# A change to a kernel

A Trainium2 kernel in raw Bass. Each change is traced through the code before it is run; then its result is given, and at the end why.

## The inputs

From the reference program:

~~~python
D_MODEL = 1024
BATCH = 1
SEQ = 2048
DEPTH = 1
DEC_BATCH = 8
DEC_SEQ = 16
PAST_LEN = 4096
CHUNK = 64
POOL_WINDOWS = (2, 4, 8, 16)
POOL_PAST = max(POOL_WINDOWS) - 1
POOL_WIDTH = D_MODEL // 4
POOL_GROUP = POOL_WIDTH // len(POOL_WINDOWS)
CONV_WIDTH = 3 * D_MODEL // 8
CONV_K = 31
SCONV_WIDTH = D_MODEL - POOL_WIDTH - CONV_WIDTH
SCONV_K = 3
MIX_WIDTH = POOL_WIDTH + CONV_WIDTH + SCONV_WIDTH
IN_WIDTH = POOL_WIDTH + 2 * CONV_WIDTH + 3 * SCONV_WIDTH
D_FF = -(-8 * D_MODEL // (3 * 256)) * 256
EPS = 1e-6
kernel_name = 'hybrid_pool_conv_streaming_step'
_drawn_inputs = setup_inputs
def setup_inputs(seed: int = 0) -> dict:
    key = jax.random.key(seed)
    ks = jax.random.split(key, 25)
    f32 = jnp.float32
    def nrm(k, shape, s):
        return jax.random.normal(k, shape, f32) * s
    D = D_MODEL
    return {
        'x_prompt': nrm(ks[0], (BATCH, SEQ, D), 1.0),
        'x_sample': nrm(ks[1], (DEC_BATCH, DEC_SEQ, D), 1.0),
        'c_prompt': nrm(ks[2], (BATCH, D), 1.0),
        'c_sample': nrm(ks[3], (DEC_BATCH, D), 1.0),
        'state_pool': nrm(ks[4], (DEPTH, DEC_BATCH, POOL_PAST, POOL_WIDTH), 1.0),
        'state_conv': nrm(ks[5], (DEPTH, DEC_BATCH, CONV_K - 1, CONV_WIDTH), 0.5),
        'state_sconv': nrm(ks[6], (DEPTH, DEC_BATCH, SCONV_K - 1, SCONV_WIDTH), 1.0),
        'w_ada': nrm(ks[7], (DEPTH, D, 6 * D), 0.5 * D ** -0.5),
        'b_ada': nrm(ks[8], (DEPTH, 6 * D), 0.02),
        'g_pre_mix': 1.0 + nrm(ks[9], (DEPTH, D), 0.05),
        'g_post_mix': 1.0 + nrm(ks[10], (DEPTH, D), 0.05),
        'g_pre_ffn': 1.0 + nrm(ks[11], (DEPTH, D), 0.05),
        'g_post_ffn': 1.0 + nrm(ks[12], (DEPTH, D), 0.05),
        'w_in': nrm(ks[13], (DEPTH, D, IN_WIDTH), D ** -0.5),
        'w_pool': nrm(ks[14], (DEPTH, len(POOL_WINDOWS), POOL_GROUP, POOL_GROUP), POOL_GROUP ** -0.5),
        's_pool': 1.0 + nrm(ks[15], (DEPTH, POOL_WIDTH), 0.05),
        'w_dw': nrm(ks[16], (DEPTH, CONV_K, CONV_WIDTH), CONV_K ** -0.5),
        'b_dw': nrm(ks[17], (DEPTH, CONV_WIDTH), 0.02),
        'ln_g': 1.0 + nrm(ks[18], (DEPTH, CONV_WIDTH), 0.05),
        'ln_b': nrm(ks[19], (DEPTH, CONV_WIDTH), 0.02),
        'w_sc': nrm(ks[20], (DEPTH, SCONV_K, SCONV_WIDTH), SCONV_K ** -0.5),
        'w_out': nrm(ks[21], (DEPTH, MIX_WIDTH, D), MIX_WIDTH ** -0.5),
        'w_gate': nrm(ks[22], (DEPTH, D, D_FF), D ** -0.5),
        'w_up': nrm(ks[23], (DEPTH, D, D_FF), D ** -0.5),
        'w_down': nrm(ks[24], (DEPTH, D_FF, D), D_FF ** -0.5),
    }
def setup_inputs(seed=0):
    import zlib
    import numpy as np
    out = dict(_drawn_inputs(seed))
    spreads = {}
    factors = {'g_post_mix': 3.474,
     'g_pre_ffn': 2.9,
     'g_post_ffn': 4.042,
     's_pool': 7.748,
     'b_dw': 8.0,
     'ln_g': 7.315,
     'ln_b': 37.401}
    for name, (base, spread) in spreads.items():
        noise = np.random.default_rng([zlib.crc32(name.encode()), seed]).standard_normal(out[name].shape)
        drawn = base * np.exp(spread * noise) if base else spread * noise
        out[name] = __import__('jax').numpy.asarray(drawn.astype(out[name].dtype))
    for name, factor in factors.items():
        out[name] = (out[name] * factor).astype(out[name].dtype)
    return out
~~~

## The kernel

This version passes the check below. Parts that the changes do not touch are left out, as marked.

~~~python
from contextlib import ExitStack
import concourse.bass as bass
from concourse import mybir
F32 = mybir.dt.float32
F32R = mybir.dt.float32r
BF16 = mybir.dt.bfloat16
ALU = mybir.AluOpType
ACT = mybir.ActivationFunctionType
P = 128
D = 1024
KD = D // P
T_SAMPLE, T_PROMPT = 128, 2048
SEQS, STEPS = 8, 16
TILES = (T_SAMPLE + T_PROMPT) // P
TB = 3
NT = [2, 3, 3, 3, 3, 3]
NB = len(NT)
T0 = [sum(NT[:b]) for b in range(NB)]
assert sum(NT) == TILES
N = TB * P
EPS = 1e-6
ROWS = 1 + SEQS
MOD_K = ROWS + 1
WINDOWS = (2, 4, 8, 16)
PAST = max(WINDOWS) - 1
NPOOL, NCONV, NSC = 2, 3, 3
TAPS, STAPS = 31, 3
HIST, SHIST = TAPS - 1, STAPS - 1
NMIX = NPOOL + NCONV + NSC
FF = 2816
NF = FF // P
ORDER = [("h", 0), ("c", 0), ("b", 0), ("a", 0), ("g", 0), ("a", 1), ("g", 1), ("h", 1), ("c", 1),
         ("b", 1), ("a", 2), ("g", 2), ("h", 2), ("c", 2), ("b", 2), ("x", 0), ("x", 1)]
NIN = len(ORDER)
SLOT = {"a": 0, "g": 3, "h": 6, "c": 9, "b": 12}
COL0 = {"x": 0, "a": 256, "g": 640, "h": 1024, "b": 1408, "c": 1792}
Y = [("h", 0), ("g", 0), ("g", 1), ("h", 1), ("h", 2), ("a", 0), ("a", 1), ("a", 2)]
Y_ROW = {"g": 0, "a": NPOOL, "h": NPOOL + NCONV}
HIGH = {("h", 0): ("c", 0), ("h", 1): ("c", 1), ("h", 2): ("c", 2),
        ("a", 0): ("b", 1), ("a", 1): ("b", 2), ("a", 2): ("b", 0)}
NY1 = NPOOL + NSC
RING = 6
LEAD = 4
ADA_FIRST, ADA_ALL = 2 * KD, 6 * KD
STREAM = [("ada", n) for n in range(ADA_FIRST)]
for j_ in range(NIN):
    STREAM.append(("in", 0, j_))
    if j_ < NIN - 1:
        STREAM += [("ada", ADA_FIRST + 2 * j_ + i_) for i_ in range(2)]
for c_ in range(NB):
    STREAM += [("out", c_, k_) for k_ in range(NMIX)]
    if c_ + 1 < NB:
        STREAM += [("in", c_ + 1, j_) for j_ in range(NIN)]
    if c_:
        STREAM += [("dn", c_ - 1, k_) for k_ in range(NF)]
    STREAM += [("gu", c_, m_, i_) for m_ in range(NF) for i_ in range(2)]
STREAM += [("dn", NB - 1, k_) for k_ in range(NF)]
TOTAL = len(STREAM)
UNIT = {key: n for n, key in enumerate(STREAM)}
SPLITS = []
for key_ in STREAM:
    SPLITS.append((SPLITS[-1] if SPLITS else 0) + (key_[0] != "ada"))
NORMS = [("M", 0), ("M", 1), ("F", 0)]
RES = [("mix", 0)]
for c_ in range(1, NB):
    if c_ + 1 < NB:
        NORMS.append(("M", c_ + 1))
    NORMS.append(("F", c_))
    RES += [("mix", c_), ("ffn", c_ - 1)]
RES.append(("ffn", NB - 1))
CHUNKS_AFTER = {0: [0, 1], 1: [2], 2: [3], 3: [4], 4: [5], 5: [6], 6: [7]}
STATS_AT = [14, 8, 8, 8, 8]
IN_PROJ = [None, (5, 5), (5, 3), (5, 3), (5, 3), (5, 3)]
IN_DOWN = 3
IN_GATE_UP = 5
HEAD, HEAD_FIRST = 8, 12
C_ID, C_EPS, C_NHALF = 0, P, P + TB
C_END = C_NHALF + TB
E_ONES, E_SELP, E_SELS, E_CNT = 0, P, 2 * P, 3 * P
E_END = E_CNT + NPOOL * PAST
Q_G1, Q_G2, Q_SP, Q_WDW, Q_BDW, Q_LG, Q_LB, Q_WSC = 0, 8, 16, 18, 18 + 93, 114, 117, 120
Q_END = Q_WSC + 9
class Steps:
    def __init__(self, sem):
        self.sem, self.n = sem, 0
    def step(self, instruction):
        instruction.then_inc(self.sem, 1)
        self.n += 1
        return self.n
def norm(kind, b):
    return NORMS.index((kind, b))
def tiles_before_norm(q):
    return sum(NT[b] for _, b in NORMS[:q])
def loads_before_norm(q):
    return sum(NT[b] for kind, b in NORMS[:q] if kind == "M")
def tiles_before_res(r):
    return sum(NT[b] for _, b in RES[:r])
def tile_order(r):
    kind, b = RES[r]
    return [0, 1] if NT[b] == 2 else [0, 1, 2] if kind == "mix" else [2, 0, 1]
def res_tile(r, t):
    return tiles_before_res(r) + tile_order(r).index(t) + 1
def res_all(r):
    return tiles_before_res(r + 1)
def evac_count(b, j):
    return NIN * b + j + 1
def ff_count(b, m):
    return NF * b + m + 1
def stage(b, i):
    return 4 * b + i + 1
def build(nc, x_all, c_all, consts, consts_a, cols, gpost, b_ada, w_ada, w_mix, w_pool, w_gu, w_dn,
          st_pool, st_conv, st_sconv, y_all, o_pool_p, o_conv_p, o_sconv_p,
          o_pool_s, o_conv_s, o_sconv_s, x1_all):
    ctx = ExitStack()
    with ctx:
        def sb(name, shape, dt=F32, scope=ctx):
            return scope.enter_context(nc.sbuf_tensor(name, shape, dt))
        def sem(name):
            return ctx.enter_context(nc.semaphore(name))
        con = sb("con", [P, C_END])
        con_a = sb("con_a", [P, E_END])
        col = sb("col", [P, Q_END])
        shsc = sb("shsc", [P, 4, KD, ROWS])
        gate1 = sb("gate1", [P, D])
        gate2 = sb("gate2", [P, D])
        gate2_first = sb("gate2_first", [P, D])
        whi = sb("whi", [P, RING, D], F32R)
        h_hi = sb("h_hi", [P, KD, N], F32R)
        h_lo = sb("h_lo", [P, KD, N], F32R)
        h_f = sb("h_f", [P, 2, N])
        xt = sb("xt", [P, TB, D])
        xr = sb("xr", [P, TB, D])
        junk = sb("junk", [P, D], BF16)
        ssq_x = sb("ssq_x", [P, TB])
        rstd_x = sb("rstd_x", [P, TB])
        ssq_m = sb("ssq_m", [P, TB])
        rstd_m = sb("rstd_m", [P, TB])
        w_pl = sb("w_pl", [P, NPOOL, P])
        xa = sb("xa", [P, NPOOL, PAST + N])
        u = sb("u", [P, NCONV, HIST + N])
        su = sb("su", [P, NSC, SHIST + N])
        s_buf = sb("s_buf", [P, 2, N])
        with ExitStack() as under:
            raw = sb("raw", [P, RING, D], scope=under)
        wlo = sb("wlo", [P, RING, D], F32R)
        with ExitStack() as under:
            pr = sb("pr", [P, 15, N], scope=under)
        y_pr = sb("y_pr", [P, 15, N], F32R)
        with ExitStack() as under:
            wsum = sb("wsum", [P, 2, PAST + N], scope=under)
        y_ws = sb("y_ws", [P, 2, PAST + N], F32R)
        with ExitStack() as under:
            mod = sb("mod", [MOD_K, 6 * D], scope=under)
            xa_s = sb("xa_s", [P, NPOOL, SEQS, PAST + STEPS], scope=under)
            u_s = sb("u_s", [P, NCONV, SEQS, HIST + STEPS], scope=under)
            su_s = sb("su_s", [P, NSC, SEQS, SHIST + STEPS], scope=under)
            c_sb = sb("c_sb", [P, KD, ROWS], scope=under)
        g_f = sb("g_f", [P, NF, N])
        with ExitStack() as under:
            c_s = sb("c_s", [P, KD, P], scope=under)
            gate1_first = sb("gate1_first", [P, D], scope=under)
        G_RING = 3
        g_hi = sb("g_hi", [P, G_RING, N], F32R)
        g_lo = sb("g_lo", [P, G_RING, N], F32R)
        ps = ctx.enter_context(nc.psum_tensor("ps", [P, 8, 512], F32))
        ident = con[:, C_ID:C_ID + P]
        eps = con[:, C_EPS:C_EPS + 1]
        ones = con_a[:, E_ONES:E_ONES + P]
        c_landed = sem("c_landed")
        const_landed = sem("const_landed")
        gpost_landed = sem("gpost_landed")
        bias_landed = sem("bias_landed")
        state_landed = sem("state_landed")
        w_pool_landed = sem("w_pool_landed")
        w_landed = [sem(f"w_landed{i}") for i in range(RING)]
        x_landed = sem("x_landed")
        res_landed = sem("res_landed")
        stored = sem("stored")
        states_stored = sem("states_stored")
        pad_zeroed = sem("pad_zeroed")
        w_pool_zeroed = sem("w_pool_zeroed")
        hist_zeroed = sem("hist_zeroed")
        c_ready = sem("c_ready")
        ada_read = sem("ada_read")
        cols_full = sem("cols_full")
        mod_ready = sem("mod_ready")
        gates_full = sem("gates_full")
        gates_made = sem("gates_made")
        w_hi = sem("w_hi")
        w_lo = sem("w_lo")
        w_used = sem("w_used")
        x_ssq = sem("x_ssq")
        x_rstd = sem("x_rstd")
        xn_ready = sem("xn_ready")
        t_full = sem("t_full")
        t_read = sem("t_read")
        sample_mod = sem("sample_mod")
        h_hi_ready = sem("h_hi_ready")
        h_lo_ready = sem("h_lo_ready")
        evac_done = sem("evac_done")
        z_ready = sem("z_ready")
        pooled_ready = sem("pooled_ready")
        yc_ready = sem("yc_ready")
        stage_full = sem("stage_full")
        stage_read = sem("stage_read")
        zc_ready = sem("zc_ready")
        zsq_ready = sem("zsq_ready")
        seed_ready = sem("seed_ready")
        zn_ready = sem("zn_ready")
        yb_ready = sem("yb_ready")
        y_hi_ready = sem("y_hi_ready")
        y_lo_ready = sem("y_lo_ready")
        mix_ssq = sem("mix_ssq")
        mix_rstd = sem("mix_rstd")
        res_tiles = sem("res_tiles")
        silu_ready = sem("silu_ready")
        g_ready = sem("g_ready")
        g_hi_ready = sem("g_hi_ready")
        g_lo_ready = sem("g_lo_ready")
        act_step = sem("act_step")
        vec_step = sem("vec_step")
        pool_step = sem("pool_step")
        x_v = x_all.rearrange("(n p) d -> p n d", p=P)
        x1_v = x1_all.rearrange("(n p) d -> p n d", p=P)
        y_v = y_all.rearrange("(n p) d -> p n d", p=P)
        def landed(n):
            return 16 * (n // RING + 1)
        def chan(ap):
            return ap.rearrange("p (k m) -> p k m", k=KD)
        def pslot(kind, j):
            return pr[:, SLOT[kind] + j, :]
        def y_low(i):
            kind, j = Y[i]
            return y_pr[:, SLOT[kind] + j, :]
        def y_high(i):
            if Y[i][0] == "g":
                return y_ws[:, Y[i][1], 0:N]
            kind, j = HIGH[Y[i]]
            return y_pr[:, SLOT[kind] + j, :]
        def mix_ps(t):
            return ps[:, 2 + 2 * t:4 + 2 * t, :].rearrange("p a n -> p (a n)")
        def gu_bank(m, i):
            return (6 if m % 2 else 0) + i
        block = ctx.enter_context(nc.Block())
        @block.sync
        def _(sp):
            def source(n):
                key = STREAM[n]
                if key[0] == "ada":
                    return w_ada[key[1]]
                if key[0] == "in":
                    return w_mix[key[2]]
                if key[0] == "out":
                    return w_mix[NIN + key[2]]
                if key[0] == "gu":
                    return w_gu[2 * key[2] + key[3]]
                return w_dn[key[2]]
            def load(*key):
                n = UNIT[key]
                if n >= RING:
                    sp.wait_ge(w_used, n - RING + 1)
                sp.dma_start(raw[:, n % RING, :], source(n)).then_inc(w_landed[n % RING], 16)
            def load_x(b):
                for t in range(NT[b]):
                    sp.dma_start(xt[:, t, :], x_v[:, T0[b] + t, :]).then_inc(x_landed, 16)
            def load_res(src, b):
                for t in range(NT[b]):
                    sp.dma_start(xr[:, t, :], src[:, T0[b] + t, :]).then_inc(res_landed, 16)
            def store(dst, kind, b):
                sp.wait_ge(res_tiles, res_all(RES.index((kind, b))))
                sp.dma_start(dst[:, T0[b]:T0[b] + NT[b], :], xr[:, 0:NT[b], :]).then_inc(stored, 16)
            def wait_stored(kind, b):
                sp.wait_ge(stored, 16 * (RES.index((kind, b)) + 1))
            sp.dma_start(c_sb[:, :, :], c_all).then_inc(c_landed, 16)
            for n in range(3):
                load("ada", n)
            load_x(0)
            sp.dma_start(con[:, :], consts).then_inc(const_landed, 16)
            sp.dma_start(con_a[:, :], consts_a).then_inc(const_landed, 16)
            sp.dma_start(col[:, :], cols).then_inc(const_landed, 16)
            sp.dma_start(mod[ROWS:MOD_K, :], b_ada).then_inc(bias_landed, 16)
            for n in range(3, ADA_FIRST):
                load("ada", n)
            for j in range(NIN):
                load("in", 0, j)
                if j < NIN - 1:
                    for i in range(2):
                        load("ada", ADA_FIRST + 2 * j + i)
                if j == 0:
                    for c in range(NPOOL):
                        sp.dma_start(xa_s[:, c, :, 0:PAST], st_pool[:, c]).then_inc(state_landed, 16)
                    for c in range(NCONV):
                        sp.dma_start(u_s[:, c, :, 0:HIST], st_conv[:, c]).then_inc(state_landed, 16)
                    for c in range(NSC):
                        sp.dma_start(su_s[:, c, :, 0:SHIST], st_sconv[:, c]).then_inc(state_landed, 16)
                if j == 4:
                    sp.wait_ge(t_full, KD)
                    load_x(1)
                if j == 6:
                    sp.wait_ge(w_pool_zeroed, 1)
                    for g in range(len(WINDOWS)):
                        h = 64 * (g % 2)
                        sp.dma_start(w_pl[h:h + 64, g // 2, h:h + 64], w_pool[g]).then_inc(w_pool_landed, 16)
                if j == 8:
                    for i, dst in enumerate((gate1, gate2)):
                        sp.dma_start(dst[:, :], gpost[i:i + 1, :].to_broadcast([P, D])).then_inc(gpost_landed, 16)
                if j == 10:
                    load_res(x_v, 0)
            def store_states(last):
                b = NB - 1 if last else 0
                sp.wait_ge(z_ready, NCONV * (b + 1))
                sp.wait_ge(pooled_ready, NPOOL * (b + 1))
                sp.wait_ge(yc_ready, NSC * (b + 1))
                n = NT[b] * P
                for c in range(NPOOL):
                    src, dst = (xa[:, c, n:n + PAST], o_pool_p) if last else (xa_s[:, c, :, STEPS:], o_pool_s)
                    sp.dma_start(dst[:, c], src).then_inc(states_stored, 16)
                for j in range(NCONV):
                    src, dst = (u[:, j, n:n + HIST], o_conv_p) if last else (u_s[:, j, :, STEPS:], o_conv_s)
                    sp.dma_start(dst[:, j], src).then_inc(states_stored, 16)
                for j in range(NSC):
                    src, dst = (su[:, j, n:n + SHIST], o_sconv_p) if last else (su_s[:, j, :, STEPS:], o_sconv_s)
                    sp.dma_start(dst[:, j], src).then_inc(states_stored, 16)
            for c in range(NB):
                for k in range(NMIX):
                    load("out", c, k)
                if c + 1 < NB:
                    for j in range(NIN):
                        load("in", c + 1, j)
                        if c == 0 and j == 4:
                            store_states(False)
                        if j == 12:
                            store(x1_v, "mix", c)
                        if j == 15 and c:
                            wait_stored("mix", c)
                            sp.wait_ge(xn_ready, norm("F", c) + 1)
                            load_res(x1_v, c - 1)
                if c:
                    for k in range(NF):
                        load("dn", c - 1, k)
                        if c == NB - 1 and k == 11:
                            store(x1_v, "mix", c)
                        if c == NB - 1 and k == 14:
                            wait_stored("mix", c)
                            sp.wait_ge(xn_ready, norm("F", c) + 1)
                            load_res(x1_v, c - 1)
                for m in range(NF):
                    for i in range(2):
                        load("gu", c, m, i)
                    if m == 4 and c + 2 < NB:
                        sp.wait_ge(t_full, KD * (norm("F", c) + 1))
                        load_x(c + 2)
                    if m == 7 and c:
                        store(y_v, "ffn", c - 1)
                    if m == 9:
                        if c:
                            wait_stored("ffn", c - 1)
                        else:
                            wait_stored("mix", 0)
                            sp.wait_ge(xn_ready, norm("F", 0) + 1)
                        load_res(*((x_v, c + 1) if c + 1 < NB else (x1_v, c)))
                    if m == 15 and c == NB - 2:
                        store_states(True)
            for k in range(NF):
                load("dn", NB - 1, k)
            r = RES.index(("ffn", NB - 1))
            for t in tile_order(r):
                sp.wait_ge(res_tiles, res_tile(r, t))
                sp.dma_start(y_v[:, T0[NB - 1] + t, :], xr[:, t, :]).then_inc(stored, 16)
            sp.wait_ge(states_stored, 16 * 2 * NMIX)
            sp.wait_ge(stored, 16 * (len(RES) - 1 + TB))
        @block.tensor
        def _(pe):
            def mm(out, lhsT, rhs, start, stop):
                return nc.tensor.matmul(out, lhsT, rhs, start=start, stop=stop, skip_group_check=True)
            def wait_split(n):
                pe.wait_ge(w_lo, SPLITS[n])
            def ada_unit(i):
                n, g, k = UNIT["ada", i], i // KD, i % KD
                pair = (0, 1, 0, 1, 2, 0)[g]
                pe.wait_ge(w_landed[n % RING], landed(n))
                for h in range(2):
                    w = slice(512 * h, 512 * h + 512)
                    last = mm(ps[:, 2 + 2 * pair + h, :], c_s[:, k, :], raw[:, n % RING, w], k == 0, k == KD - 1)
                last.then_inc(w_used, 1)
            def ada_columns(first, bank):
                for i in range(2):
                    for k in range(KD):
                        c0, o = (first + i) * D + k * P, (i * KD + k) * MOD_K
                        last = nc.tensor.transpose(ps[:, bank, o:o + MOD_K], mod[:, c0:c0 + P], ident[0:MOD_K, 0:MOD_K])
                last.then_inc(cols_full, 1)
            def gate_rows(i, bank):
                g, e = ((2, E_SELS), (2, E_SELP), (5, E_SELS), (5, E_SELP))[i]
                for h in range(2):
                    c0 = g * D + 512 * h
                    last = mm(ps[:, bank + h, :], con_a[0:MOD_K, e:e + P], mod[:, c0:c0 + 512], True, True)
                last.then_inc(gates_full, 1)
            def transposes(q, k):
                if k == 0:
                    pe.wait_ge(xn_ready, q + 1)
                if k >= 2:
                    pe.wait_ge(t_read, KD * q + k - 1)
                for t in range(NT[NORMS[q][1]]):
                    last = nc.tensor.transpose(ps[:, k % 2, t * P:(t + 1) * P], xt[:, t, k * P:(k + 1) * P], ident)
                last.then_inc(t_full, 1)
            def by_columns(n, out, q, w, wait_h):
                s = n % RING
                w_h, w_l = chan(whi[:, s, :]), chan(wlo[:, s, :])
                for k in range(KD):
                    if wait_h:
                        pe.wait_ge(h_lo_ready, KD * q + k + 1)
                    mm(out, w_h[:, k, :], h_hi[:, k, 0:w], k == 0, False)
                    mm(out, w_h[:, k, :], h_lo[:, k, 0:w], False, False)
                    last = mm(out, w_l[:, k, :], h_hi[:, k, 0:w], False, k == KD - 1)
                last.then_inc(w_used, 1)
            def project(b, j):
                n, q, w = UNIT["in", b, j], norm("M", b), NT[b] * P
                if j >= 2:
                    pe.wait_ge(evac_done, evac_count(b, j - 2))
                else:
                    pe.wait_ge(t_read, KD * q + KD - 1 + j)
                wait_split(n)
                by_columns(n, ps[:, j % 2, 0:w], q, w, j == 0)
            def by_rows(n, high, low, first, end, nt, r, ff=None):
                s = n % RING
                for t in range(nt):
                    if first and r is not None and t < NT[RES[r][1]]:
                        pe.wait_ge(res_tiles, res_tile(r, t))
                    if first and ff is not None and t == TB - 1:
                        pe.wait_ge(silu_ready, ff_count(ff, NF - 1))
                        pe.wait_ge(g_ready, ff_count(ff, NF - 1))
                    c = slice(t * P, (t + 1) * P)
                    for st, mv, one, two in ((high, whi, first, False), (high, wlo, False, False),
                                             (low, whi, False, end)):
                        for h in range(2):
                            w = slice(512 * h, 512 * h + 512)
                            last = mm(ps[:, 2 + 2 * t + h, :], st[:, c], mv[:, s, w], one, two)
                last.then_inc(w_used, 1)
            def mix_out(c, k):
                n, r = UNIT["out", c, k], RES.index(("mix", c))
                pe.wait_ge(y_lo_ready, NMIX * c + k + 1)
                if k == 0 and c == 0:
                    pe.wait_ge(gates_made, 4)
                wait_split(n)
                by_rows(n, y_high(k), y_low(k), k == 0, k == NMIX - 1, NT[c], r - 1 if r else None,
                        c - 1 if c else None)
            def down(b, k):
                n, r = UNIT["dn", b, k], RES.index(("ffn", b))
                at = NF * b + k
                pe.wait_ge(g_lo_ready, at + 1)
                wait_split(n)
                by_rows(n, g_hi[:, at % G_RING, :], g_lo[:, at % G_RING, :], k == 0, k == NF - 1, NT[b], r - 1,
                        b if b == NB - 1 else None)
            def gate_up(b, m):
                q, w = norm("F", b), NT[b] * P
                for i in range(2):
                    n = UNIT["gu", b, m, i]
                    if m >= 2:
                        pe.wait_ge(g_ready if i else silu_ready, ff_count(b, m - 2))
                    elif m == 0:
                        pe.wait_ge(t_read, KD * q + KD - 1 + i)
                    elif i == 0:
                        pe.wait_ge(res_tiles, res_tile(RES.index(("ffn", b - 1)), NT[b - 1] - 1) if b
                                   else res_all(0))
                    wait_split(n)
                    by_columns(n, ps[:, gu_bank(m, i), 0:w], q, w, m == 0 and i == 0)
            def statistics(b, i):
                w = NT[b] * P
                out = ps[:, 2 + i, 0:w]
                if i < NPOOL:
                    if b == 0 and i == 0:
                        pe.wait_ge(w_pool_landed, 16 * len(WINDOWS))
                        pe.wait_ge(ada_read, 6)
                    pe.wait_ge(pooled_ready, NPOOL * b + i + 1)
                    last = mm(out, w_pl[:, i, :], pslot("g", i)[:, 0:w], True, True)
                elif i == 2:
                    pe.wait_ge(z_ready, NCONV * (b + 1))
                    for j in range(NCONV):
                        last = mm(out, ones, pslot("a", j)[:, 0:w], j == 0, j == NCONV - 1)
                else:
                    pe.wait_ge(zsq_ready, NCONV * (b + 1))
                    for j in range(NCONV):
                        last = mm(out, ones, pslot("b", j)[:, 0:w], j == 0, j == NCONV - 1)
                last.then_inc(stage_full, 1)
            pe.wait_ge(c_ready, 1)
            for i in range(ADA_FIRST):
                ada_unit(i)
            pe.wait_ge(const_landed, 48)
            pe.wait_ge(bias_landed, 16)
            pe.wait_ge(ada_read, 2)
            ada_columns(0, 6)
            for k in range(KD):
                transposes(0, k)
            for j in range(NIN):
                project(0, j)
                if j < NIN - 1:
                    for i in range(ADA_FIRST + 2 * j, ADA_FIRST + 2 * j + 2):
                        if i == 2 * KD:
                            pe.wait_ge(ada_read, 1)
                        elif i == 3 * KD:
                            pe.wait_ge(ada_read, 2)
                        elif i == 4 * KD:
                            pe.wait_ge(mod_ready, 2)
                        elif i == 5 * KD:
                            pe.wait_ge(ada_read, 3)
                        ada_unit(i)
            pe.wait_ge(ada_read, 6)
            pe.wait_ge(evac_done, evac_count(0, NIN - 1))
            ada_columns(3, 0)
            gate_rows(0, 6)
            for i in range(4):
                statistics(0, i)
            pe.wait_ge(gates_made, 1)
            gate_rows(1, 6)
            pe.wait_ge(stage_read, stage(0, 1))
            gate_rows(2, 2)
            pe.wait_ge(gates_made, 2)
            gate_rows(3, 6)
            for c in range(NB):
                for k in range(NMIX):
                    mix_out(c, k)
                    if c + 1 < NB:
                        for ch in CHUNKS_AFTER.get(k, []):
                            if ch == 0 and c:
                                pe.wait_ge(silu_ready, ff_count(c - 1, NF - 2))
                                pe.wait_ge(g_ready, ff_count(c - 1, NF - 2))
                            elif ch == 0:
                                pe.wait_ge(mod_ready, 4)
                            transposes(norm("M", c + 1), ch)
                if c + 1 < NB:
                    for j in range(NIN):
                        project(c + 1, j)
                if c == 0:
                    pe.wait_ge(evac_done, evac_count(1, NIN - 1))
                    for ch in range(KD):
                        transposes(norm("F", 0), ch)
                else:
                    for k in range(NF):
                        down(c - 1, k)
                        ch = (k - 6) // 2
                        if k >= 6 and k % 2 == 0 and ch < KD:
                            if ch == 0 and c + 1 < NB:
                                pe.wait_ge(evac_done, evac_count(c + 1, NIN - 1))
                            transposes(norm("F", c), ch)
                for m in range(NF):
                    if c + 1 < NB and m == STATS_AT[c]:
                        pe.wait_ge(res_tiles, res_all(RES.index(("ffn", c - 1)) if c else 0))
                        for i in range(3):
                            statistics(c + 1, i)
                    if c + 1 < NB and m == STATS_AT[c] + 3:
                        statistics(c + 1, 3)
                    gate_up(c, m)
            for k in range(NF):
                down(NB - 1, k)
        @block.scalar
        def _(act):
            own = Steps(act_step)
            def high(n):
                s = n % RING
                act.wait_ge(w_landed[s], landed(n))
                nc.scalar.activation(whi[:, s, :], raw[:, s, :], ACT.Copy).then_inc(w_hi, 1)
            def ahead(*key):
                n = UNIT[key] + LEAD
                if n < TOTAL and STREAM[n][0] != "ada":
                    high(n)
            def x_square(q, t):
                kind, b = NORMS[q]
                if kind == "M":
                    if t == 0:
                        act.wait_ge(x_landed, 16 * (loads_before_norm(q) + NT[b]))
                    src = xt[:, t, :]
                else:
                    act.wait_ge(res_tiles, res_tile(RES.index(("mix", b)), t))
                    src = xr[:, t, :]
                before = tiles_before_norm(q) + t
# ... lines 576 to 579 left out
            def x_normalise(q, t):
                kind, b = NORMS[q]
                if t == 0:
                    act.wait_ge(x_rstd, q + 1)
                    if kind == "F":
                        act.wait_ge(t_full, KD * q)
                src = xt if kind == "M" else xr
                i = nc.scalar.activation(xt[:, t, :], src[:, t, :], ACT.Copy, scale=rstd_x[:, t:t + 1])
                if t == NT[b] - 1:
                    i.then_inc(xn_ready, 1)
            def mix_squares(kind, b):
                r = RES.index((kind, b))
                act.wait_ge(w_used, UNIT[("out", b, NMIX - 1) if kind == "mix" else ("dn", b, NF - 1)] + 1)
                for i, t in enumerate(tile_order(r)):
                    if tiles_before_res(r) + i:
                        act.wait_ge(mix_ssq, tiles_before_res(r) + i)
                    nc.scalar.activation(junk[:, :], mix_ps(t), ACT.Square, scale=D ** -0.5, accum_out=ssq_m[:, t:t + 1])\
                        .then_inc(mix_ssq, 1)
# ... lines 598 to 610 left out
            def h_split(q, k):
                w = NT[NORMS[q][1]] * P
                act.wait_ge(t_read, KD * q + k + 1)
                nc.scalar.activation(h_hi[:, k, 0:w], h_f[:, k % 2, 0:w], ACT.Copy).then_inc(h_hi_ready, 1)
# ... lines 615 to 628 left out
            def pooled_out(b, c):
                w = NT[b] * P
                act.wait_ge(stage_full, stage(b, c))
                nc.scalar.activation(pslot("g", c)[:, 0:w], ps[:, 2 + c, 0:w], ACT.Copy,
                                     scale=col[:, Q_SP + c:Q_SP + c + 1]).then_inc(stage_read, 1)
            def mean_out(b):
                w = NT[b] * P
                act.wait_ge(stage_full, stage(b, 2))
                nc.scalar.activation(pslot("g", 2)[:, 0:w], ps[:, 4, 0:w], ACT.Copy, scale=1.0 / (NCONV * P))\
                    .then_inc(stage_read, 1)
            def centred_squares(b):
                w = NT[b] * P
                for j in range(NCONV):
                    act.wait_ge(zc_ready, NCONV * b + j + 1)
                    nc.scalar.activation(pslot("b", j)[:, 0:w], pslot("a", j)[:, 0:w], ACT.Square).then_inc(zsq_ready, 1)
            def var_out(b):
                w = NT[b] * P
                act.wait_ge(stage_full, stage(b, 3))
                r, v = pslot("b", 0)[:, 0:w], pslot("g", 2)[:, 0:w]
                nc.scalar.activation(v, ps[:, 5, 0:w], ACT.Identity, scale=1.0 / (NCONV * P), bias=eps)\
                    .then_inc(stage_read, 1)
                act.wait_ge(stage_read, stage(b, 3))
                at = own.step(nc.scalar.activation(r, v, ACT.Ln))
                act.wait_ge(act_step, at)
                nc.scalar.activation(r, r, ACT.Exp, scale=-0.5).then_inc(seed_ready, 1)
            def y_split(b, i):
                kind, c = Y[i]
                w = NT[b] * P
                if kind == "g":
                    act.wait_ge(stage_read, stage(b, c))
                    act.wait_ge(pooled_ready, NPOOL * (b + 1))
                elif kind == "h":
                    act.wait_ge(yc_ready, NSC * b + c + 1)
                else:
                    act.wait_ge(yb_ready, NCONV * b + c + 1)
                nc.scalar.activation(y_high(i)[:, 0:w], pslot(kind, c)[:, 0:w], ACT.Copy).then_inc(y_hi_ready, 1)
            def conformer_out(b):
                w = NT[b] * P
                for j in range(NCONV):
                    act.wait_ge(zn_ready, NCONV * b + j + 1)
                    nc.scalar.activation(pslot("a", j)[:, 0:w], pslot("a", j)[:, 0:w], ACT.Silu,
                                         scale=col[:, Q_LG + j:Q_LG + j + 1],
                                         bias=col[:, Q_LB + j:Q_LB + j + 1]).then_inc(yb_ready, 1)
                for i in range(NY1, NMIX):
                    y_split(b, i)
            def hidden_high(b, k):
                at = NF * b + k
                act.wait_ge(g_ready, at + 1)
                if at >= G_RING:
                    b0, k0 = divmod(at - G_RING, NF)
                    act.wait_ge(w_used, UNIT["dn", b0, k0] + 1)
                w = NT[b] * P
                nc.scalar.activation(g_hi[:, at % G_RING, 0:w], g_f[:, k, 0:w], ACT.Copy).then_inc(g_hi_ready, 1)
# ... lines 682 to 686 left out
            def ada_out(g):
                pair = (0, 1, 0, 1, 2, 0)[g]
                act.wait_ge(w_used, UNIT["ada", KD * g + KD - 1] + 1)
                nc.scalar.activation(mod[0:ROWS, g * D:(g + 1) * D], mix_ps(pair)[0:ROWS, :], ACT.Copy)\
                    .then_inc(ada_read, 1)
# ... lines 692 to 806 left out
        def _(pool):
            steps = Steps(pool_step)
            def rstd(ssq, out, t0, t1, done):
                w, n = slice(t0, t1), t1 - t0
                at = steps.step(nc.gpsimd.tensor_tensor(ssq[:, w], ssq[:, w], con[:, C_EPS:C_EPS + n], ALU.add))
                pool.wait_ge(pool_step, at)
                nc.gpsimd.tensor_tensor(out[:, w], ssq[:, w], con[:, C_NHALF:C_NHALF + n], ALU.pow)\
                    .then_inc(done, 1)
            def x_rstds(kind, b):
                q = norm(kind, b)
                pool.wait_ge(x_ssq, tiles_before_norm(q + 1))
                rstd(ssq_x, rstd_x, 0, NT[b], x_rstd)
            def mix_rstds(kind, b):
                r = RES.index((kind, b))
                first = tile_order(r)[0]
                pool.wait_ge(mix_ssq, tiles_before_res(r) + 1)
                rstd(ssq_m, rstd_m, first, first + 1, mix_rstd)
                pool.wait_ge(mix_ssq, res_all(r))
                rest = (1, NT[b]) if first == 0 else (0, first)
                rstd(ssq_m, rstd_m, *rest, mix_rstd)
            nc.gpsimd.memset(c_s[:, :, :], 0.0).then_inc(pad_zeroed, 1)
            nc.gpsimd.memset(w_pl[:, :, :], 0.0).then_inc(w_pool_zeroed, 1)
            pool.wait_ge(const_landed, 48)
            x_rstds("M", 0)
            x_rstds("M", 1)
            for c in range(NB):
                mix_rstds("mix", c)
                x_rstds("F", c)
                if c:
                    mix_rstds("ffn", c - 1)
                if c + 2 < NB:
                    x_rstds("M", c + 2)
            mix_rstds("ffn", NB - 1)
        @block.vector
        def _(dve):
            own = Steps(vec_step)
            def after(at):
                if at is not None:
                    dve.wait_ge(vec_step, at)
            tt = nc.vector.tensor_tensor
            stt = nc.vector.scalar_tensor_tensor
            def seqs(ap):
                return ap.rearrange("p (s t) -> p s t", s=SEQS)
            def low(n):
                s = n % RING
                dve.wait_ge(w_hi, SPLITS[n])
                tt(wlo[:, s, :], raw[:, s, :], whi[:, s, :].bitcast(F32), ALU.subtract).then_inc(w_lo, 1)
            def ahead(*key):
                n = UNIT[key] + LEAD
                if n < TOTAL and STREAM[n][0] != "ada":
                    low(n)
            def columns(i, bank):
                dve.wait_ge(cols_full, i + 1)
                src = ps[:, bank, 0:2 * KD * MOD_K].rearrange("p (n m) -> p n m", m=MOD_K)
                dst = shsc[:, 2 * i:2 * i + 2, :, :].rearrange("p i k r -> p (i k) r")
                after(own.step(nc.vector.tensor_copy(dst, src[:, :, 0:ROWS])))
                tt(dst, dst, src[:, :, ROWS:MOD_K].to_broadcast([P, 2 * KD, ROWS]), ALU.add).then_inc(mod_ready, 1)
                g0 = (Q_G1, Q_G2)[i]
                dve.wait_ge(mod_ready, (1, 3)[i])
                stt(shsc[:, 2 * i + 1, :, :], shsc[:, 2 * i + 1, :, :], 1.0,
                    col[:, g0:g0 + KD].unsqueeze(2).to_broadcast([P, KD, ROWS]), ALU.add, ALU.mult)\
                    .then_inc(mod_ready, 1)
            def gate(i, bank):
                dve.wait_ge(gates_full, i + 1)
                src = ps[:, bank:bank + 2, :].rearrange("p a n -> p (a n)")
                dst, by = ((gate1_first, gate1), (gate1, gate1), (gate2_first, gate2), (gate2, gate2))[i]
                tt(dst[:, :], src, by[:, :], ALU.mult).then_inc(gates_made, 1)
# ... lines 874 to 886 left out
            def h_rest(q, k):
                w = NT[NORMS[q][1]] * P
                dve.wait_ge(h_hi_ready, KD * q + k + 1)
                tt(h_lo[:, k, 0:w], h_f[:, k % 2, 0:w], h_hi[:, k, 0:w].bitcast(F32), ALU.subtract)\
                    .then_inc(h_lo_ready, 1)
            def hidden_low(b, k):
                at, w = NF * b + k, NT[b] * P
                s = at % G_RING
                dve.wait_ge(g_hi_ready, at + 1)
                tt(g_lo[:, s, 0:w], g_f[:, k, 0:w], g_hi[:, s, 0:w].bitcast(F32), ALU.subtract).then_inc(g_lo_ready, 1)
            def residual(kind, b):
                r = RES.index((kind, b))
                order = tile_order(r)
                def scaled(i, t):
                    if i < 2:
                        dve.wait_ge(mix_rstd, 2 * r + 1 + i)
                    by = (gate1_first if kind == "mix" else gate2_first) if b == 0 and t == 0 else \
                        (gate1 if kind == "mix" else gate2)
                    return own.step(stt(mix_ps(t), mix_ps(t), rstd_m[:, t:t + 1], by[:, :], ALU.mult, ALU.mult))
                at = scaled(0, order[0])
                for i, t in enumerate(order):
                    then = scaled(i + 1, order[i + 1]) if i + 1 < len(order) else None
                    after(at)
                    if i == 0:
# ... lines 911 to 919 left out
                def both(samples, prompt):
                    if first:
                        own.step(samples())
                    return prompt()
                def keep_history(buf, j, n_hist):
                    own.step(nc.vector.tensor_copy(buf[:, j, 0:n_hist], buf[:, j, np_:np_ + n_hist]))
                def glu(j):
                    dve.wait_ge(evac_done, evac_count(b, ORDER.index(("g", j))))
                    a, g = pslot("a", j), pslot("g", j)
                    return own.step(both(
                        lambda: tt(u_s[:, j, :, HIST:], seqs(a[:, 0:P]), seqs(g[:, 0:P]), ALU.mult),
                        lambda: tt(u[:, j, HIST:HIST + np_], a[:, pc], g[:, pc], ALU.mult)))
# ... lines 932 to 1070 left out
            def advance(mixer, count):
                for _ in range(count):
                    next(mixer, None)
            def finish(mixer):
                for _ in mixer:
                    pass
            def centre(b):
                w = NT[b] * P
                dve.wait_ge(stage_read, stage(b, 2))
                for j in range(NCONV):
                    z = pslot("a", j)[:, 0:w]
                    tt(z, z, pslot("g", 2)[:, 0:w], ALU.subtract).then_inc(zc_ready, 1)
            def y_rest(b, i0, i1):
                w = NT[b] * P
                for i in range(i0, i1):
                    dve.wait_ge(y_hi_ready, NMIX * b + i + 1)
                    tt(y_low(i)[:, 0:w], pslot(*Y[i])[:, 0:w], y_high(i)[:, 0:w].bitcast(F32), ALU.subtract)\
                        .then_inc(y_lo_ready, 1)
            def normalise(b):
                w = NT[b] * P
                dve.wait_ge(seed_ready, b + 1)
                r, v, e = (pslot(*x)[:, 0:w] for x in (("b", 0), ("g", 2), ("b", 1)))
                after(own.step(tt(e, v, r, ALU.mult)))
                after(own.step(tt(e, e, r, ALU.mult)))
                after(own.step(nc.vector.tensor_scalar(e, e, -0.5, 1.5, ALU.mult, ALU.add)))
                after(own.step(tt(r, r, e, ALU.mult)))
                for j in range(NCONV):
                    z = pslot("a", j)[:, 0:w]
                    tt(z, z, r, ALU.mult).then_inc(zn_ready, 1)
# ... lines 1100 to 1200 left out
def kernel(x_prompt, x_sample, c_prompt, c_sample, state_pool, state_conv, state_sconv,
# ... lines 1202 to 1207 left out
    def c(a):
        return np.ascontiguousarray(a)
    def channel_cols(a):
        n, ch = a.shape
        return a.T.reshape(ch // P, P, n).transpose(1, 0, 2)
# ... lines 1213 to 1215 left out
    consts[:, C_ID:C_ID + P] = np.eye(P)
    consts[:, C_EPS:C_EPS + TB] = EPS
    consts[:, C_NHALF:C_NHALF + TB] = -0.5
    consts_a = np.zeros((P, E_END), np.float32)
    consts_a[:, E_ONES:E_ONES + P] = 1
# ... lines 1221 to 1233 left out
    def stationary_units(w):
        return w.reshape(KD, P, -1, P).transpose(2, 1, 0, 3).reshape(-1, P, D)
# ... lines 1236 to 1242 left out
    def state_cols(a):
        bb, rows, ch = a.shape
        return a.transpose(2, 0, 1).reshape(ch // P, P, bb, rows).transpose(1, 0, 2, 3)
# ... lines 1246 to 1254 left out
    aps = [nc.dram_tensor(f"in_{k}", v.shape, F32, kind="ExternalInput").ap() for k, v in ins.items()]
    aps += [nc.dram_tensor(f"out_{k}", s, F32, kind="ExternalOutput").ap() for k, s in outs.items()]
    aps.append(nc.dram_tensor("x1_all", (TILES * P, D), F32, kind="Internal").ap())
    build(nc, *aps)
    r = run_bass_kernel_spmd(nc, [{f"in_{k}": v for k, v in ins.items()}], core_ids=[0]).results[0]
    def state_rows(a, seqs):
        a = a.reshape(P, a.shape[1], seqs, -1)
        return c(a.transpose(2, 3, 1, 0).reshape(1, seqs, a.shape[3], -1))
# ... lines 1263 to 1268 left out
~~~

## The check

Each version is built for the chip and then run in the instruction-level simulator with its race detector on. The run must end, and the outputs must be finite and agree with the reference within bounds. A version can fail by a data race, a semaphore race, a deadlock, NaN or inf, wrong values, a read of memory that it has not written, or a refusal by the build. The simulator fills memory that was never written with NaN and refuses most reads of bytes that still belong to an earlier tile. The race detector takes semaphore waits and drains, with what follows from them, as order. Queue order serves between TensorE's matmuls and transposes, except in the row-tile case below; on another engine it does not order a compute instruction's write after an earlier compute instruction's read, whatever the distance. It also counts as data races, when nothing orders them, two engines on one PSUM bank and 32-partition quadrant, reads included; two matmuls from different row tiles of one tiling mode into one bank and quadrant; and two Pool instructions in which different Q7 cores both read or both write the same 16 partitions, the cores being counted from each operand's start partition. A wait on an engine's compute instruction covers its earlier compute instructions. Most reads of SBUF or PSUM bytes last written under another tensor's name are refused, padding included.

## Change 1, to the kernel above

~~~diff
--- before.py
+++ after.py
@@ -13,7 +13,7 @@
 SEQS, STEPS = 8, 16
 TILES = (T_SAMPLE + T_PROMPT) // P
 TB = 3
-NT = [2, 3, 3, 3, 3, 3]
+NT = [3, 3, 3, 3, 3, 2]
 NB = len(NT)
 T0 = [sum(NT[:b]) for b in range(NB)]
 assert sum(NT) == TILES
~~~

### Trace

1. The diff has one hunk. `NT` goes from `[2, 3, 3, 3, 3, 3]` to `[3, 3, 3, 3, 3, 2]`. It alters `T0`, the `NT[b]` widths and loops of blocks 0 and 5, `tile_order`, and counts built on them, such as `x_landed`, `res_landed`, `res_tiles`, `mix_ssq`, `stored`. It also alters which block uses PSUM banks 6 and 7 (`mix_ps(2)`). No buffer, semaphore or instruction kind is new.

2. Shapes. 3·5 + 2 = 17 and `TILES` = 2176/128 = 17, so `assert sum(NT) == TILES` holds. `T0` = [0, 3, 6, 9, 12, 15]. `TB` stays 3 and N = 384, and no block is wider than 384. Buffers keep their sizes; the sample tile is still tile 0 of block 0.

3. Block 0 with three tiles. Does `mix_out(0, 0)` hit banks 6 and 7 too early? `gate_rows(3, 6)` writes them and DVE's `gate` reads them with `.then_inc(gates_made, 1)`. Before the first matmul stands `pe.wait_ge(gates_made, 4)`, so all four gate reads are done. That line closes it. `statistics(0, i)` uses banks 2 to 5, 384 columns of 512.

4. Tile order. `tile_order` of ("ffn", 0) is now [2, 0, 1], and of ("ffn", 5) is [0, 1]. In `mix_rstds`, first = 0 gives rest (1, `NT[b]`), and first = 2 gives rest (0, 2), so every tile gets a root. `gate_up(1, 1)` waits for `res_tile(RES.index(("ffn", 0)), 2)`, the first tile of that order, which frees banks 6 and 7. These agree.

5. Lost wait for the last block. In `by_rows`, `if first and ff is not None and t == TB - 1` never holds when nt = 2. `mix_out(5, 0)` and `down(5, 0)` therefore skip the `silu_ready` and `g_ready` waits. Do they need them? With t in 0..1 they write banks 2 to 5, and the waits protect banks 6 and 7 from `gu_bank(21, i)` = 6 and 7. Neither call touches those banks.

6. `down(4, 0)` is different: nt = 3, r − 1 is ("mix", 5) with two tiles, and ff is `None`. At t = 2 the test `t < NT[RES[r][1]]` is false, so banks 6 and 7 are written without a wait of their own. Their last readers are the ACT and DVE evacuation of `gate_up(4, 21)`. At t = 0 the PE has already waited for `res_tile(r, 0)` of ("mix", 5), a DVE increment that covers earlier DVE instructions. Whether the last g product stands before that residual is in lines left out, so this race remains possible and unproved.

7. States at the end. `store_states(True)` uses n = `NT[5] * P` = 256, reading `u[:, j, 256:286]` for 30 history rows. With 256 prompt columns after HIST = 30, the last 30 columns are indices 256 to 285. This is consistent. The `residual`, `pooling` and `short_conv` bodies are partly left out.

8. Final stores on `stored`. RES has 12 entries. `store(x1_v, "mix", c)` runs for c = 0..4 at `j == 12` and for c = 5 at `k == 11`: six. `store(y_v, "ffn", c - 1)` runs for c = 1..5 at `m == 7`: five. That is 11 DMAs, 11·16 = 176.

9. Then `for t in tile_order(r)` with r = ("ffn", 5) issues one DMA per tile. Before the change there were three, giving 176 + 48 = 224. Now `tile_order` returns [0, 1], giving 176 + 32 = 208. Is the final wait derived from `NT`? It reads `sp.wait_ge(stored, 16 * (len(RES) - 1 + TB))` = 16·(11 + 3) = 224. `TB` is the constant 3. No other printed DMA increments `stored`; SP issues them all, and SP's own program is printed whole. The value stops at 208.

10. The other waits on `stored` use `16 * (RES.index(...) + 1)`. The largest is ("ffn", 4) at index 10, or 176, which is met. `states_stored` needs 16·2·8 = 256 and gets eight DMAs in each of two calls. Only the last line of SP is unsatisfiable.

11. Weighing. The certain fault, on every schedule, is SP waiting for 224 on a semaphore that ends at 208, so the run cannot end. The bank 6 and 7 order in `down(4, 0)` is a lesser possibility and is probably covered by DVE order. The forecast is a hang at SP's final `stored` wait.

Verdict before the run: it deadlocks (chance of passing: 2 in 100).

### Result

The version deadlocked.

~~~text
DeadlockException: Deadlock detected!
simulate(): machine quiescent with 5 timeline(s) still parked — deadlock:
  Core 0: SP is stuck at I-22346 (UnconditionalBranch, just after kernel.py:369): stored (Sem114) is 208 and must be >= 224. Everything found on this core that adds to it has run; SP I-1374 (DMACopy, kernel.py:369) is the last in program order.
  Core 0: PE is stuck at I-22354 (EventSemaphore, just after kernel.py:375): barrier_Pool_Activation_PE_DVE_SP_release (Sem97) is 0 and must be >= 1. PL I-22361 (EventSemaphore) would add 4, but comes 1 instruction after I-22360, where PL is stuck.
  Core 0: DVE is stuck at I-22356 (EventSemaphore, just after kernel.py:912): barrier_Pool_Activation_PE_DVE_SP_release (Sem97) is 0 and must be >= 1. PL I-22361 (EventSemaphore) would add 4, but comes 1 instruction after I-22360, where PL is stuck.
  Core 0: ACT is stuck at I-22352 (EventSemaphore, just after kernel.py:596): barrier_Pool_Activation_PE_DVE_SP_release (Sem97) is 0 and must be >= 1. PL I-22361 (EventSemaphore) would add 4, but comes 1 instruction after I-22360, where PL is stuck.
  Core 0: PL is stuck at I-22360 (EventSemaphore, just after kernel.py:813): barrier_Pool_Activation_PE_DVE_SP_gather (Sem96) is 3 and must be >= 4. SP I-22357 (Drain, just after kernel.py:369) would add 1, but comes 1 instruction after I-22346, where SP is stuck.
~~~

## Trying a fix

Step 9 found it: SP parks with `stored` at 208 against 224, because the last wait counts `TB` = 3 final stores while `NT[5]` is 2. The wait must count `NT[NB - 1]`. PE, ACT, DVE and Pool only await SP at the closing barrier.

~~~diff
--- before.py
+++ after.py
@@ -369,5 +369,5 @@
                 sp.dma_start(y_v[:, T0[NB - 1] + t, :], xr[:, t, :]).then_inc(stored, 16)
             sp.wait_ge(states_stored, 16 * 2 * NMIX)
-            sp.wait_ge(stored, 16 * (len(RES) - 1 + TB))
+            sp.wait_ge(stored, 16 * (len(RES) - 1 + NT[NB - 1]))
         @block.tensor
         def _(pe):
~~~

The wait becomes 16·(11 + 2) = 208, exactly what the stores supply. Step 6's banks 6 and 7 look safe: in the passing kernel `mix_out(5, 0)` waited for the last `g_ready` before the residual of ("mix", 5) could run, so DVE must place that product first, and `down(4, 0)` waits for that residual. Left-out lines may still hide a race or a width slip in the three-tile block 0. Chance of passing: 80 in 100.

The patched version passed the check.

The run confirms that SP's final wait is met and that no hidden fault shows in the check; it was not run on a chip. The patch cures the fault: the wait still covers all stores, adds no order and gives up nothing. The forecast's order for banks 6 and 7 carries the passing kernel's DVE order over to the new `NT`, which rests on left-out lines; the clean run agrees with it.

## Why change 1 failed

A wait above the sum of all increments never ends. That follows from the code and the run. Before the change `NT[5]` was 3, equal to `TB`, so a constant could stand in for the last block's tile count. On a chip SP's wait would not end either (not run): the Trainium skill's page on debugging hangs names unsatisfiable semaphore waits as a kernel-level cause of hangs.

The trace in hindsight. Step 9 decided it, with the eleven earlier stores counted in step 8; both hold on recount, as does the count for `states_stored` in step 10.

Step 6 left a second possible fault open, a race on banks 6 and 7 in `down(4, 0)`. The patched version has the same access, since its patch touches only the final wait, and the race detector raised nothing. That settles the doubt for the check; for the chip it stays not run. Step 7's history slice also stands unchanged in the patched version.

To carry over. When a change alters how many increments a loop gives a semaphore, recount each wait on that semaphore whose target does not follow the loop's count (here the one built on `TB`), the final wait on stores included.
